# A change to a kernel

A Trainium2 kernel in Tile. Each change is traced through the code before it is run; then its result is given, and at the end why.

## The inputs

From the reference program:

~~~python
D_MODEL = 1024
BATCH = 1
SEQ = 2048
DEPTH = 1
DEC_BATCH = 1
DEC_SEQ = 32
PAST_LEN = 2048
CHUNK = 64
PAST_CHUNKS = 8
BAND = PAST_CHUNKS * CHUNK
W_LRU = D_MODEL // 2
LRU_BLOCKS = 8
LRU_BLOCK = W_LRU // LRU_BLOCKS
CONV_W = 4
RG_C = 8.0
HEAD_DIM = 64
W_ATT = D_MODEL // 2
N_HEADS = W_ATT // HEAD_DIM
MAX_REL = 256
PLE_DIM = 256
EPS = 1e-6
NEG = -1e30
IN_WIDTH = 2 * W_LRU + 4 * W_ATT
SPLITS = [W_LRU, 2 * W_LRU, 2 * W_LRU + W_ATT, 2 * W_LRU + 2 * W_ATT, 2 * W_LRU + 3 * W_ATT]
kernel_name = 'hybrid_rglru_chunkband_stream_step'
_drawn_inputs = setup_inputs
def setup_inputs(seed: int = 0) -> dict:
    key = jax.random.key(seed)
    ks = jax.random.split(key, 32)
    nrm = lambda k, s, sc: jax.random.normal(k, s, jnp.float32) * sc
    keep_s = min(BAND, PAST_LEN)
    u = jax.random.uniform(ks[20], (DEPTH, W_LRU), jnp.float32, 0.9, 0.999) ** (1.0 / RG_C)
    return {
        'x_prompt': nrm(ks[0], (BATCH, SEQ, D_MODEL), 1.0),
        'x_sample': nrm(ks[1], (DEC_BATCH, DEC_SEQ, D_MODEL), 1.0),
        'p_prompt': nrm(ks[2], (DEPTH, BATCH, SEQ, PLE_DIM), 1.0),
        'p_sample': nrm(ks[3], (DEPTH, DEC_BATCH, DEC_SEQ, PLE_DIM), 1.0),
        'cache_k': nrm(ks[4], (DEPTH, DEC_BATCH, keep_s, N_HEADS, HEAD_DIM), 1.0),
        'cache_v': nrm(ks[5], (DEPTH, DEC_BATCH, keep_s, N_HEADS, HEAD_DIM), 1.0),
        'state_conv': nrm(ks[6], (DEPTH, DEC_BATCH, CONV_W - 1, W_LRU), 1.0),
        'state_lru': nrm(ks[7], (DEPTH, DEC_BATCH, W_LRU), 0.5),
        'norm_g': 1.0 + nrm(ks[8], (DEPTH, D_MODEL), 0.01),
        'w_in': nrm(ks[9], (DEPTH, D_MODEL, IN_WIDTH), D_MODEL ** -0.5),
        'conv_w': nrm(ks[10], (DEPTH, CONV_W, W_LRU), CONV_W ** -0.5),
        'conv_b': nrm(ks[11], (DEPTH, W_LRU), 0.01),
        'gate_a_w': nrm(ks[12], (DEPTH, LRU_BLOCKS, LRU_BLOCK, LRU_BLOCK), LRU_BLOCK ** -0.5),
        'gate_a_b': nrm(ks[13], (DEPTH, W_LRU), 0.01),
        'gate_x_w': nrm(ks[14], (DEPTH, LRU_BLOCKS, LRU_BLOCK, LRU_BLOCK), LRU_BLOCK ** -0.5),
        'gate_x_b': nrm(ks[15], (DEPTH, W_LRU), 0.01),
        'lru_lambda': jnp.log(u / (1.0 - u)),
        'q_norm_g': 1.0 + nrm(ks[16], (DEPTH, HEAD_DIM), 0.01),
        'k_norm_g': 1.0 + nrm(ks[17], (DEPTH, HEAD_DIM), 0.01),
        'rel_bias': nrm(ks[18], (DEPTH, 2 * MAX_REL + 1, N_HEADS), 0.1),
        'w_out': nrm(ks[19], (DEPTH, W_LRU + W_ATT, D_MODEL), (W_LRU + W_ATT) ** -0.5),
        'ple_norm_g': 1.0 + nrm(ks[21], (DEPTH, D_MODEL), 0.01),
        'w_ple_gate': nrm(ks[22], (DEPTH, D_MODEL, D_MODEL), D_MODEL ** -0.5),
        'w_ple_proj': nrm(ks[23], (DEPTH, PLE_DIM, D_MODEL), PLE_DIM ** -0.5),
    }
def setup_inputs(seed=0):
    import zlib
    import numpy as np
    out = dict(_drawn_inputs(seed))
    spreads = {}
    factors = {'cache_k': 2.861,
     'norm_g': 5.959,
     'gate_a_b': 53.511,
     'gate_x_b': 34.258,
     'q_norm_g': 8.0,
     'k_norm_g': 5.711,
     'rel_bias': 8.0,
     'ple_norm_g': 64.0,
     'conv_b': 6.633}
    for name, (base, spread) in spreads.items():
        noise = np.random.default_rng([zlib.crc32(name.encode()), seed]).standard_normal(out[name].shape)
        drawn = base * np.exp(spread * noise) if base else spread * noise
        out[name] = __import__('jax').numpy.asarray(drawn.astype(out[name].dtype))
    for name, factor in factors.items():
        out[name] = (out[name] * factor).astype(out[name].dtype)
    return out
~~~

## The kernel

This version passes the check below. Parts that the changes do not touch are left out, as marked.

~~~python
import math
from contextlib import ExitStack, nullcontext
import concourse.bass as bass
import concourse.tile as tile
from concourse import mybir
from concourse._compat import with_exitstack
F32 = mybir.dt.float32
F16 = mybir.dt.float16
BF16 = mybir.dt.bfloat16
U32 = mybir.dt.uint32
AF = mybir.ActivationFunctionType
OP = mybir.AluOpType
AX = mybir.AxisListType
PSUM = bass.MemoryType.PSUM
DRAM = bass.MemoryType.DRAM
D = 1024
SEQ = 2048
NS = 32
NT = SEQ // 128
CW = 256
NCH = SEQ // CW
H = 8
HD = 64
# ... lines 24 to 26 left out
SAMPLE = -1
LAG, SP = 5, 3
@with_exitstack
def hybrid_layer(
# ... lines 31 to 34 left out
    cols, gains, rel_bias,
    y_prompt, y_sample, out_pk, out_pv, out_sk, out_sv, out_small,
):
    nc = tc.nc
    def pool(name, bufs=1, space=None, stack=ctx, side="left"):
        kw = dict(name=name, bufs=bufs)
        if space is not DRAM:
            kw["side"] = side
        if space is not None:
            kw["space"] = space
        if space is not DRAM:
            kw["reuse_waits"] = "tile"
        return stack.enter_context(tc.tile_pool(**kw))
    cp = pool("const")
    dp = pool("dram", space=DRAM)
    sm = pool("small", bufs=2)
    col = cp.tile([128, 64], F32, name="col")
    nc.sync.dma_start(col, cols)
    gq_b = cp.tile([128, HD], F32, name="gq_b")
    gk_b = cp.tile([128, HD], F32, name="gk_b")
    nc.sync.dma_start(gq_b, bass.AP(tensor=gains.tensor, offset=gains.offset, ap=[[0, 128], [1, HD]]))
    nc.sync.dma_start(gk_b, bass.AP(tensor=gains.tensor, offset=gains.offset + HD, ap=[[0, 128], [1, HD]]))
    G, PG, CWT, CB, BA, BX, LAM, SCV, SLR = 0, 8, 16, 32, 36, 40, 44, 48, 60
# ... lines 58 to 61 left out
    def floor2(dst, src):
        nc.vector.tensor_scalar(dst, src, 1e-30, None, op0=OP.max)
        nc.vector.tensor_scalar(dst.bitcast(U32), dst.bitcast(U32), EXPMASK, None, op0=OP.bitwise_and)
    ident, ones = cp.tile([128, 128], BF16, name="ident"), cp.tile([128, 128], BF16, name="ones")
    nc.vector.memset(ones, 1.0)
    nc.gpsimd.affine_select(out=ident, in_=ones, compare_op=OP.is_equal, fill=0.0, base=0, pattern=[[-1, 128]],
                            channel_multiplier=1)
    def all_max(dst, src, after=None):
        p2 = sm.tile([128, 1], F32, tag="p2", name="p2")
# ... lines 71 to 77 stand in the diff
    def rstd(dst, ssq, mul, add, n=1):
        R = dst.shape[0]
        nc.gpsimd.tensor_scalar(dst, ssq, mul, add, op0=OP.mult, op1=OP.add)
        nc.gpsimd.tensor_tensor(dst, dst, pw[:R, :n], op=OP.pow)
    def absmax(dst, src):
        nc.vector.tensor_reduce(dst, src, axis=AX.X if len(src.shape) == 2 else AX.XY, op=OP.max,
                                apply_absolute_value=True)
# ... lines 85 to 87 left out
    mbL = c1("mbL", NCH + 1)
    u_q, u_k, u_v, u_g, u_pe, u_xl, u_gl = (c1(f"u{j}") for j in range(7))
    u_out, u_pg = ([c1(f"u{n}{j}") for j in range(2)] for n in ("o", "p"))
    e_q, e_k, ratC = (c1(f"e{j}") for j in range(3))
    scP, nscP, iscP, ratS, sS, mbS, mgq = (c1(f"s{j}") for j in range(7))
    gkq0, gkqP, gkS = (c1(f"gkq{j}", HD) for j in range(3))
    gqS = gkq0
    xT_s = cp.tile([128, 16, NS], F16, name="xT_s")
    hl_s = cp.tile([128, 2, 4, NS], F16, name="hl_s")
    def rows(i):
        return NS if i == SAMPLE else 128
    def spool(name, shape, dtype, sample):
        return [dp.tile(shape, dtype, name=f"{name}{t}") for t in range(NT)] + [dp.tile(sample, dtype, name=f"{name}s")]
    q_d = spool("qd", [128, 8, 128], F16, [128, 8, NS])
    kv_d = spool("kvd", [128, 2, 1024], F16, [128, 2, 1024])
# ... lines 103 to 109 stand in the diff
    we_d = dp.tile([128, 2, 2, 2, 512], F16, name="wed")
    def w_max(absums, after=None):
        m = sm.tile([128, 1], F32, tag="m", name="m")
        nc.vector.tensor_reduce(m, absums, axis=AX.X, op=OP.max)
        ma = sm.tile([128, 1], F32, tag="ma", name="ma")
        all_max(ma, m, after)
        return ma
    def w_factors(ma, gcol, gsrc, u, u_mul):
        mul = 2.0 ** 14
        if gcol is not None:
            nc.vector.tensor_scalar(ma, ma, gb[:, gcol:gcol + 1], None, op0=OP.mult)
            mul = 2.0 ** 13
        r = sm.tile([128, 1], F32, tag="r", name="r")
        nc.vector.reciprocal(r, ma)
        nc.vector.tensor_scalar(u, ma, u_mul / mul, None, op0=OP.mult)
        sg = sm.tile([128, 8], F32, tag="sg", name="sg")
        if gcol is not None:
            nc.vector.tensor_scalar(sg, col[:, gsrc:gsrc + 8], r, mul, op0=OP.mult, op1=OP.mult)
        else:
            nc.vector.tensor_scalar(sg[:, 0:1], r, mul, None, op0=OP.mult)
        return sg
    def split(hi, lo, src, s, hi_eng="pool"):
        if hi_eng == "pool":
            nc.gpsimd.tensor_scalar(hi, src, s, 1.0, op0=OP.mult, op1=OP.mult)
        elif hi_eng == "act":
            nc.scalar.activation(hi, src, AF.Copy, scale=s)
        else:
            nc.vector.tensor_scalar(hi, src, s, None, op0=OP.mult)
        nc.vector.scalar_tensor_tensor(lo, src, s, hi, op0=OP.mult, op1=OP.subtract)
    def T(tag, shape, dtype, bufs, p):
        return p.tile(shape, dtype, tag=tag, name=tag, bufs=bufs)
    def bc(v, R, n=HD):
        return v.unsqueeze(2).to_broadcast([R, v.shape[-1], n])
    def heads(t, R):
        return t[:R].rearrange("p (h d) -> p h d", h=H)
    def gain(g, R):
        return g[:R].unsqueeze(1).to_broadcast([R, H, HD])
    def products(ps, R, l, r, first, last):
        for j, (a, e) in enumerate(((0, 0), (0, 1), (1, 0))):
            if R == NS:
                m = nc.tensor.matmul(ps[j * NS:(j + 1) * NS], lhsT=l(a), rhs=r(e), start=first, stop=last)
            else:
                m = nc.tensor.matmul(ps[:R], lhsT=l(a), rhs=r(e), start=first and j == 0, stop=last and j == 2)
        return m
    def sum3(z, ps):
        nc.scalar.activation(z[:NS], ps[:NS], AF.Copy)
        for j in range(1, 3):
            nc.vector.tensor_tensor(z[:NS], ps[j * NS:(j + 1) * NS], z[:NS], op=OP.add)
    esr, esp, esl, es0 = ExitStack(), ExitStack(), ExitStack(), ExitStack()
    wp = pool("wbig", bufs=4, side="right")
    xtp = pool("xt", stack=esr, side="right")
    pv = pool("pv", stack=esr, side="right")
    pr = pool("pr", stack=esp, side="right")
    wlp = pool("wlp", stack=esl)
    lc = pool("lc", stack=esl)
# ... lines 165 to 172 stand in the diff
        all_max(gb[:, j:j + 1], gmax[:, j:j + 1])
    def Tp(tag, shape, dtype=F32, bufs=1):
        return (pv if tag in ("t512", "vTo", "ga") else pr).tile(shape, dtype, tag=tag, name=tag, bufs=bufs)
    xraw, xTa, xT = {}, {}, {}
    def load_x(i):
        x = Tp("x", [128, D], F32, 1)
        nc.sync.dma_start(x[:rows(i)], x_sample[0] if i == SAMPLE else x_prompt[0, i * 128:(i + 1) * 128, :])
        xraw[i] = x
    def prep_x(i):
        R, x = rows(i), xraw.pop(i)
        xn = Tp("xn", [128, 2, D], F16)
        ssq = sm.tile([128, 1], F32, tag="ssq", name="ssq")
        nc.scalar.activation(xn[:R, 0], x[:R], AF.Square, scale=2.0 ** -8, accum_out=ssq[:R])
        rs = sm.tile([128, 1], F32, tag="rs", name="rs")
        rstd(rs[:R], ssq[:R], 2.0 ** -14, EPS * 2.0 ** -20)
        split(xn[:R, 0], xn[:R, 1], x[:R], rs[:R])
        if i == SAMPLE:
            t = xT_s
        else:
            if i % 2 == 0:
                xT[i // 2] = T("xT", [128, 2, 16, 128], F16, 2, xtp)
# ... lines 194 to 196 left out
    wA = {b: wp.tile([128, 8, 2, 512], F16, tag="w", name=f"wA{b}") for b in (1, 0, 2, 3)}
    wl = [wlp.tile([128, 8, 2, 512], F16, name=f"wl{j}") for j in range(2)]
    wA[4], wA[5] = wl
    uA = {0: u_q, 1: u_k, 2: u_v, 3: u_g, 4: u_xl, 5: u_gl}
# ... lines 201 to 206 left out
    def prep_w_in(b, sts):
        a = sm.tile([128, 4], F32, tag="abs4", name="abs4")
        for j in range(4):
            junk = Tp("hlA", [128, D], BF16, 2)
            nc.scalar.activation(junk, sts[j].rearrange("p a b -> p (a b)"), AF.Abs, accum_out=a[:, j:j + 1])
        with tc.high_priority():
            ma = w_max(a)
            sg = w_factors(ma, 0, G, uA[b], 2.0 ** -10)
# ... lines 215 to 218 left out
    pj, last_mm = {}, []
    def proj(i, b):
        R = rows(i)
        ps = ps_p.tile([128, 512], F32, tag="p", name="psp")
# ... lines 223 to 225 left out
        if i == SAMPLE:
            z = Tp("t512", [128, 512], F32, 2)
            sum3(z, ps)
            ps = z
        pj[i, b] = ps
        POST[b](i)
    def head_norm(ps, R, mul, add):
        sq = Tp("t512", [128, 512], F32, 2)
        nc.scalar.activation(sq[:R], ps[:R], AF.Square)
        ssq = sm.tile([128, H], F32, tag="ssqh", name="ssqh")
        nc.vector.tensor_reduce(ssq[:R], heads(sq, R), axis=AX.X, op=OP.add)
        f = sm.tile([128, H], F32, tag="fh", name="fh")
        rstd(f[:R], ssq[:R], mul, add[:R], H)
        return f
    def post_k(i):
        R, ps = rows(i), pj.pop((i, 1))
        f = head_norm(ps, R, 2.0 ** -6, e_k)
        kf = Tp("t512", [128, 512], F32, 2)
        nc.vector.tensor_tensor(heads(kf, R), heads(ps, R), bc(f[:R], R), op=OP.mult)
        if i == SAMPLE or i >= NT - 4:
            ko = Tp("t512", [128, 512], F32, 2)
            nc.gpsimd.tensor_tensor(heads(ko, R), heads(kf, R), gain(gk_b, R), op=OP.mult)
            nc.sync.dma_start(out_sk if i == SAMPLE else out_pk[(i - NT + 4) * 128:(i - NT + 5) * 128, :], ko[:R])
        nc.gpsimd.tensor_tensor(heads(kf, R), heads(kf, R), gain(gkS if i == SAMPLE else gkqP, R), op=OP.mult)
        kN = Tp("kN", [128, H, 2, HD], F16)
        nc.scalar.activation(kN[:R, :, 0], heads(kf, R), AF.Copy)
        nc.vector.tensor_tensor(kN[:R, :, 1], heads(kf, R), kN[:R, :, 0], op=OP.subtract)
        t = Tp("kTo", [128, H, 128], F16, 1)
        nc.sync.dma_start_transpose(out=t[:, :, :R], in_=kN[:R].rearrange("p a b d -> p (a b d)"))
        nc.sync.dma_start(kv_d[i][:, 0, :H * R].rearrange("p (h n) -> p h n", h=H), t[:, :, :R])
    def post_q(i):
        R, ps = rows(i), pj.pop((i, 0))
        f = head_norm(ps, R, 2.0 ** -30, e_q)
        qf = Tp("t512", [128, 512], F32, 2)
        nc.vector.tensor_tensor(heads(qf, R), heads(ps, R), bc(f[:R], R), op=OP.mult)
        if i == SAMPLE:
            nc.gpsimd.tensor_tensor(heads(qf, R), heads(qf, R), gain(gqS, R), op=OP.mult)
        qN = Tp("qN", [128, 2, 512], F16)
        nc.scalar.activation(qN[:R, 0], qf[:R], AF.Copy)
        nc.gpsimd.tensor_tensor(qN[:R, 1], qf[:R], qN[:R, 0], op=OP.subtract)
        t = Tp("qTo", [128, 8, 128], F16, 1)
        nc.sync.dma_start_transpose(out=t[:, :, :R], in_=qN[:R].rearrange("p a b -> p (a b)"))
# ... lines 268 to 274 stand in the diff
            vo = Tp("t512", [128, 512], F32, 2)
            nc.scalar.activation(vo[:R], ps[:R], AF.Copy, scale=u_v[:R])
            nc.sync.dma_start(out_sv if i == SAMPLE else out_pv[(i - NT + 4) * 128:(i - NT + 5) * 128, :], vo[:R])
        nc.sync.dma_start(kv_d[i][:R, 1], t[:R].rearrange("p a b -> p (a b)"))
    def post_g(i):
        R, ps = rows(i), pj.pop((i, 3))
        sg = Tp("t512", [128, 512], F32, 2)
        t = Tp("ga", [128, 512], F32, 1)
        if i > 12:
            nc.scalar.activation(sg, ps, AF.Tanh, scale=u_g2)
            nc.vector.tensor_scalar(sg, sg, u_g2, u_g2, op0=OP.mult, op1=OP.add)
            nc.vector.tensor_tensor(t, ps, sg, op=OP.mult)
        else:
            nc.scalar.activation(sg[:R], ps[:R], AF.Sigmoid, scale=u_g[:R])
            nc.vector.scalar_tensor_tensor(t[:R], ps[:R], u_g[:R], sg[:R], op0=OP.mult, op1=OP.mult)
        nc.sync.dma_start(ga_d[i], t[:R])
    POST = {0: post_q, 1: post_k, 2: post_v, 3: post_g}
# ... lines 292 to 333 stand in the diff
                nc.vector.scalar_tensor_tensor(kN[:, :, 1], src, sS, kN[:, :, 0], op0=OP.mult, op1=OP.subtract)
# ... lines 335 to 398 stand in the diff
    def TC(name, shape, dtype=F32):
        return lc.tile(shape, dtype, name=name)
    gw, gwl = (TC(n, [128, 2, 4, 128], F16) for n in ("gw", "gwl"))
    sx, bxs, cl, bnd, ug = TC("sx", [128, 4]), TC("bxs", [128, 4]), TC("cl", [128, 4]), TC("bnd", [128, 2, 4]), TC("ug", [128, 1])
    small = TC("small", [128, 32])
    def lru_factors():
        g4 = stg_tile()
        gf = g4.rearrange("p a (b c) -> p a b c", b=4)
        for o in range(2):
            for t, src in enumerate((gate_a_w, gate_x_w)):
                e = t if o == 0 else 1 - t
                for d in range(2):
                    nc.sync.dma_start(gf[d * 64:(d + 1) * 64, o, :, e * 64:(e + 1) * 64],
                                      bass.AP(tensor=src.tensor, offset=src.offset + o * 4096,
                                              ap=[[64, 64], [8192, 4], [1, 64]]))
        xb, bd, sp_q, sp_p = (TC(n, [128, 4]) for n in ("xb", "bd", "spq", "spp"))
        nc.vector.tensor_reduce(xb, col[:, SCV:SCV + 12].rearrange("p (g k) -> p g k", k=3), axis=AX.X, op=OP.max,
                                apply_absolute_value=True)
        nc.vector.tensor_scalar(bd, xb, 0.0, 2.0 ** 35, op0=OP.mult, op1=OP.add)
        nc.vector.tensor_scalar(bd, bd, u_xl, None, op0=OP.mult)
        nc.vector.tensor_tensor(xb, xb, bd, op=OP.max)
        nc.vector.tensor_reduce(bd, col[:, CWT:CWT + 16].rearrange("p (k g) -> p g k", k=4), axis=AX.X, op=OP.add,
                                apply_absolute_value=True)
        nc.vector.tensor_tensor(bd, bd, xb, op=OP.mult)
        nc.vector.scalar_tensor_tensor(xb, col[:, CB:CB + 4], -1.0, col[:, CB:CB + 4], op0=OP.mult, op1=OP.max)
        nc.vector.tensor_tensor(bd, bd, xb, op=OP.add)
        floor2(bd, bd)
        nc.vector.reciprocal(sx, bd)
        nc.vector.tensor_scalar(sx, sx, 2.0 ** 14, None, op0=OP.mult)
        for o in range(2):
            for d in range(2):
                nc.scalar.activation(bnd[d * 64:(d + 1) * 64, o], bd[o * 64:(o + 1) * 64], AF.Copy)
            nc.scalar.activation(bxs[o * 64:(o + 1) * 64], col[(1 - o) * 64:(2 - o) * 64, BX:BX + 4], AF.Copy)
            nc.vector.tensor_tensor(gf[:, o], gf[:, o], bnd[:, o].unsqueeze(2).to_broadcast([128, 4, 128]), op=OP.mult)
        gm = sm.tile([128, 1], F32, tag="mm", name="gm")
        absmax(gm, g4)
        ga_ = sm.tile([128, 1], F32, tag="mma", name="gma")
# ... lines 436 to 444 left out
        nc.scalar.activation(sp_y, sp_y, AF.Exp, scale=-1.0)
# ... lines 446 to 450 left out
        for j in range(8, -1, -1):
            nc.vector.tensor_tensor(sp_p, sp_p, sp_q, op=OP.mult)
            nc.vector.tensor_scalar(sp_p, sp_p, 1.0 / (2 * j + 1), None, op0=OP.add)
        nc.vector.tensor_tensor(sp_p, sp_p, sp_z, op=OP.mult)
        nc.vector.tensor_scalar(sp_y, lam, -1.0, 0.0, op0=OP.mult, op1=OP.max)
        nc.vector.scalar_tensor_tensor(sp_p, sp_p, 2.0, sp_y, op0=OP.mult, op1=OP.add)
        nc.vector.tensor_scalar(cl, sp_p, -8.0, None, op0=OP.mult)
    C, hist, xs_l, hlast = {}, {}, {}, {}
    def bc4(a, n):
        return a.unsqueeze(2).to_broadcast([128, 4, n])
    def width(c):
        return NS if c == SAMPLE else CW
    def l_proj(c, g):
        n = width(c)
        pt = ps_x.tile([128, 2, CW], F32, tag="x", name="psx")
        for j in range(2):
            i = 0
            for k in range(8):
                for a, e in ((0, 0), (0, 1), (1, 0)):
                    if c == SAMPLE:
                        rhs, o = xT_s[:, e * 8 + k], pt[:, j, :n]
                    else:
                        rhs = xT[c][:, :, e * 8 + k, :]
                        o = pt[:, j].rearrange("p (a b) -> p a b", a=2)
                    m = nc.tensor.matmul(o, lhsT=wl[j][:, k, a, g * 128:(g + 1) * 128], rhs=rhs, start=i == 0, stop=i == 23)
                    i += 1
        last_mm[:] = [m]
        if g == 0:
            b = "s" if c == SAMPLE else ""
            C[c] = {k: TL(k + b, [128, 4, n if b else CW], F32, nb) for k, nb in (("i4", 1 if b else 2), ("sl4", 1 if b else 2))}
        xl = TL("xl", [128, CW + 3])
        if c == 0:
            nc.vector.memset(xl[:, 0:3], 0.0)
        elif c == SAMPLE:
            nc.vector.tensor_copy(xl[:, 0:3], col[:, SCV + 3 * g:SCV + 3 * g + 3])
        else:
# ... lines 487 to 493 stand in the diff
        if c != SAMPLE:
            hist[g] = hb
        xc = C[c]["i4"][:, g, :n]
        nc.gpsimd.tensor_scalar(xc, xl[:, 0:n], col[:, CWT + g:CWT + g + 1], col[:, CB + g:CB + g + 1],
                                op0=OP.mult, op1=OP.add)
        for k in range(1, 4):
            nc.vector.scalar_tensor_tensor(xc, xl[:, k:k + n], col[:, CWT + 4 * k + g:CWT + 4 * k + g + 1],
                                           xc, op0=OP.mult, op1=OP.add)
        l_split(c, g)
# ... lines 503 to 509 stand in the diff
            nc.vector.scalar_tensor_tensor(X[w, o, :n], xc[q], sx[q, g:g + 1], X[q, o, :n], op0=OP.mult,
                                           op1=OP.subtract)
        xs_l[c, g] = X
    def l_gates(c, g):
# ... lines 514 to 522 stand in the diff
            for o in range(2):
                for w in (gw, gwl):
                    nc.tensor.matmul(pt[:, o, :n], lhsT=w[:, o, g], rhs=X[:, o, :n], start=w is gw, stop=w is gwl)
        for o in range(2):
            q, w = slice(o * 64, o * 64 + 64), slice((1 - o) * 64, (2 - o) * 64)
            nc.scalar.activation(r[q], pt[q, o, :n], AF.Sigmoid, scale=ug[q], bias=col[q, BA + g:BA + g + 1])
            nc.scalar.activation(i[q], pt[w, o, :n], AF.Sigmoid, scale=ug[w], bias=bxs[w, g:g + 1])
# ... lines 530 to 554 stand in the diff
    def l_halves(c):
        n, t = width(c), C.pop(c)
        m, mb = t["sl4"][:, :, :n], mbL[:, c % (NCH + 1):][:, :1]
        all_max(mb, t["mm"], last_mm[0])
        s = sm.tile([128, 1], F32, tag="ms", name="ms")
        nc.vector.reciprocal(s, mb)
        nc.vector.tensor_scalar(s, s, 2.0 ** 14, None, op0=OP.mult)
        if c == SAMPLE:
            split(hl_s[:, 0], hl_s[:, 1], m, s)
            return
        hl = TL("hl", [128, 2, 2, 4, 128], F16)
        m = m.rearrange("p g (t w) -> p t g w", t=2)
        for j in range(2):
# ... lines 568 to 579 stand in the diff
        for _ in range(7):
            yield
        l_halves(c)
        yield
    def run(*gens):
        for g in gens:
            for _ in g:
                pass
    def staging():
        return [T("stw", [128, 2, 512], F32, 8, st0) for _ in range(4)]
    def norm_eps(u, e, m):
        nc.vector.tensor_tensor(e, u, u, op=OP.mult)
        nc.vector.reciprocal(e, e)
# ... lines 593 to 595 left out
    load_w_in(1, stg[1])
    with tc.issue_after(prep_x(0).ins):
        load_x(1)
        stg[0] = staging()
        load_w_in(0, stg[0])
        later = wl[1].rearrange("p k a n -> p (k a n)").bitcast(F32).rearrange("p (j k n) -> p j k n", j=4, k=2)
# ... lines 602 to 612 stand in the diff
    floor2(mbP, mgq)
    nc.vector.tensor_scalar(scP, mbP, 2.0 ** -26, None, op0=OP.mult)
    nc.vector.tensor_scalar(nscP, mbP, -(2.0 ** -26), None, op0=OP.mult)
    nc.vector.reciprocal(iscP, mbP)
    nc.vector.tensor_scalar(gkqP, gkq0, iscP, 2.0 ** 11, op0=OP.mult, op1=OP.mult)
    nc.vector.tensor_scalar(iscP, iscP, 2.0 ** 26, None, op0=OP.mult)
    norm_eps(u_k, e_k, 1.0)
    proj(0, 1)
    prep_x(1)
    load_x(2)
    prep_w_in(0, stg[0])
    norm_eps(u_q, e_q, 2.0 ** -24)
    proj(1, 1)
    stg[4] = staging()
    load_w_in(4, stg[4])
# ... lines 628 to 642 left out
    last_w = load_w_in(3, stg[3])
    prep_w_in(5, stg[5])
    proj(3, 1)
    with tc.issue_after(last_w.ins):
# ... lines 647 to 651 left out
    lt.append(pool("lt", stack=esl))
# ... lines 653 to 672 left out
    for c in range(2, NCH - 2):
        steps = [(i, b) for i in (2 * c, 2 * c + 1) for b in (1, 0, 2, 3)]
        lp, ls = ls, l_steps(c - 1)
        for n, (i, b) in enumerate(steps):
            next(ls, None)
            proj(i, b)
            next(ls, None)
# ... lines 680 to 686 stand in the diff
                prep_x(SAMPLE)
            if c == SP and 4 <= n < 8:
                proj(SAMPLE, (1, 0, 2, 3)[n - 4])
            if c == SP + 1:
                next(lss, None)
                next(lss, None)
            x_pair(n, c + 1)
    c = NCH - 2
    def dense(lp, ls, steps):
        for t in steps:
            next(ls, None)
            if t is not None:
# ... lines 699 to 703 left out
    for _ in bg:
        pass
    for _ in lss:
# ... lines 707 to 742 left out
    bp = pool("bias")
    qp = pool("qp")
    at = pool("at")
    ch = pool("ch")
    ao = pool("ao")
    ol = pool("ol")
    ps_s = pool("ps_s", bufs=2, space=PSUM)
    ps_o = pool("ps_o", bufs=1, space=PSUM)
    units, acc, sums = {}, {}, {}
    kv, qT, sgT, nkv = {}, {}, {}, [0]
    def load_kv(key):
        first = nkv[0] % 6 == 0
        nkv[0] += 1
        t = kv[key] = T("kv", [128, 2, 1024], F16, 1 if first else 5, qp if first else at)
        src = kc_d[key[1]] if isinstance(key, tuple) else kv_d[key]
        if key == SAMPLE:
            nc.sync.dma_start(t[:, 0, :H * NS], src[:, 0, :H * NS])
            nc.sync.dma_start(t[:NS, 1], src[:NS, 1])
        else:
            nc.sync.dma_start(t, src)
    def k_of(key):
        return kv[key][:, 0, :H * (NS if key == SAMPLE else 128)].rearrange("p (h n) -> p h n", h=H)
    def v_of(key):
        return kv[key][:, 1].rearrange("p (e n) -> p e n", e=2)
    def load_q(i):
        t = T("qT", [128, 2, 8, 128], F16, 2, qp)
        for r in range(2):
            if i == SAMPLE:
                for e in range(2):
                    nc.sync.dma_start(t[r * 64:(r + 1) * 64, e, :, :NS], q_d[i][e * 64:(e + 1) * 64])
            else:
                nc.sync.dma_start(t[r * 64:(r + 1) * 64], q_d[i].rearrange("(e d) j n -> d e j n", e=2))
        qT[i] = t
    def load_sg(i):
        sgT[i] = T("ga", [128, 512], F32, 1, ao)
        nc.sync.dma_start(sgT[i][:rows(i)], ga_d[i])
    bias = T("bias", [128, H, 640], F32, 1, bp)
# ... lines 780 to 786 stand in the diff
        if i == SAMPLE:
            return [(("c", j), 128) for j in range(4)] + [(SAMPLE, NS)]
        return [(j, 128) for j in range(max(0, i - 4), i + 1)]
# ... lines 790 to 796 stand in the diff
        return [tuple(u + p + 2 * j for j in range(m)) for u in range(0, H, 2 * m) for p in range(2)]
    def unit_parts(i, u):
        hs, W = unit_heads(i)[u], 128 * (min(i, 4) + 1)
        if i == SAMPLE:
            return [(h, NS, slice(j * NS, (j + 1) * NS), 0) for j, h in enumerate(hs)], 512 + NS, 640
        return [(h, 128, slice(0, 128), j * W) for j, h in enumerate(hs)], W, W * len(hs)
    def u_scores(i, u):
        ks = keys_of(i)
        ps = ps_s.tile([128, 640], F32, tag="s", name="pss")
        q = qT[i]
        parts, W, WP = unit_parts(i, u)
        for together in [parts] if i == SAMPLE else [[p] for p in parts]:
            for j, (key, n) in enumerate(ks):
                k = k_of(key)
                for a in range(2):
                    for h, R, rw, c0 in together:
                        c = slice(c0 + j * 128, c0 + j * 128 + n)
                        last_mm[0] = nc.tensor.matmul(ps[rw, c], lhsT=q[:, h % 2, a * 4 + h // 2, :R], rhs=k[:, h, :n],
                                         start=a == 0, stop=a == 1)
        m = 1 if i == SAMPLE else len(parts)
        mx = sm.tile([128, m], F32, tag=f"mx{m}", name="mx", bufs=3)
        if i == SAMPLE:
            S = biasS[u]
            nc.vector.scalar_tensor_tensor(S[:, :W], ps[:, :W], ratS, S[:, :W], op0=OP.mult, op1=OP.add)
            nc.vector.tensor_reduce(mx, S[:, :W], axis=AX.X, op=OP.max)
        else:
            S = T("S", [128, 640], F32, 3, ch)
            for j, (h, _, _, c0) in enumerate(parts):
                nc.vector.tensor_tensor_reduce(out=S[:, c0:c0 + W], in0=ps[:, c0:c0 + W], in1=bias[:, h, 640 - W:],
                                               op0=OP.add, op1=OP.max, scale=1.0, scalar=-3e38, accum_out=mx[:, j:j + 1])
        nb = sm.tile([128, m], F32, tag=f"nb{m}", name="nb", bufs=3)
        nc.vector.tensor_scalar(nb, mx, nscP, LN1024, op0=OP.mult, op1=OP.add)
        for j in range(m):
            e, c0 = (u, 0) if i == SAMPLE else parts[j][0::3]
            nc.scalar.activation(S[:, c0:c0 + W], S[:, c0:c0 + W], AF.Exp, bias=nb[:, j:j + 1], scale=scP,
                                 accum_out=sums[i][:, e:e + 1])
        units[i, u] = S
    def u_split(i, u):
        P = units[i, u]
        parts, W, WP = unit_parts(i, u)
        W = W if i == SAMPLE else WP
        hl = T("Phl", [128, 1280], F16, 3, ch)
# ... lines 839 to 849 left out
    def u_pv(i, u):
        t, ks = units.pop((i, u)), keys_of(i)
        nk = len(ks)
        parts, _, WP = unit_parts(i, u)
        if u == 0:
            acc[i] = ps_o.tile([128, 512], F32, tag="o", name="pso")
            if i == SAMPLE:
                acc["cache"] = ps.tile([128, 512], F32, tag="o", name="psc")
        for together in [parts] if i == SAMPLE else [[p] for p in parts]:
            for j, (key, n) in enumerate(ks):
                v = v_of(key)
                o = acc["cache"] if i == SAMPLE and j < 4 else acc[i]
                first = j == 0 or (i == SAMPLE and j == 4)
# ... lines 863 to 880 left out
    S = {}
    def a_out(i):
        R, o = rows(i), acc.pop(i)
# ... lines 884 to 889 left out
            nc.vector.scalar_tensor_tensor(a2, acc.pop("cache")[:, :2 * HD], ratC, a2, op0=OP.mult, op1=OP.add)
# ... lines 891 to 900 left out
        S[i] = {"A": halves(at_, R, mb, "A", 512, ao, 2), "mb": mb}
    def o_load(i):
        R, s = rows(i), S.setdefault(("o", i), {})
# ... lines 904 to 918 left out
    def o_out(i):
        R, s = rows(i), S["o", i]
# ... lines 921 to 925 left out
        h, L = s["h"], s["L"]
        for j in (1, 0):
            for half in range(2):
                w = wO[f"o{half}"]
                c = slice(half * 512, half * 512 + 512)
                pt = ps.tile([128, 512], F32, tag="o", name="psu")
# ... lines 932 to 934 left out
                if i == SAMPLE:
                    z = T("gt", [128, 512], F32, 3, ot)
                    sum3(z, pt)
                    pt = z
# ... lines 939 to 950 left out
    def o_gate(i):
        R, s = rows(i), S.pop(("o", i))
        end = i == SAMPLE
        for c0, W in ((0, 512), (512, 512)):
            half, c, o = c0 // 512, slice(c0, c0 + W), slice(c0 % 512, c0 % 512 + W)
# ... lines 956 to 991 left out
    slots = [(i, u) for i in range(NT) for u in range(len(unit_heads(i)))]
# ... lines 993 to 1003 left out
    for n, (i, u) in enumerate(slots):
# ... lines 1005 to 1018 left out
        elif fl is None:
            esr.close()
            wgp, ot = pool("wgp", side="right"), pool("ot", side="right")
            ps = pool("ps", bufs=3, space=PSUM, side="right")
# ... lines 1023 to 1027 left out
        else:
            ready = 8 * sum(1 for m in done if n - m >= 3) - used[0]
# ... lines 1030 to 1050 left out
    for _ in range(4):
# ... lines 1052 to 1056 left out
    for _ in range(4):
# ... lines 1058 to 1060 left out
    for _ in fl:
# ... lines 1062 to 1101 left out
~~~

## The check

Each version is built for the chip and then run in the instruction-level simulator with its race detector on. The run must end, and the outputs must be finite and agree with the reference within bounds. A version can fail by a data race, a semaphore race, a deadlock, NaN or inf, wrong values, a read of memory that it has not written, or a refusal by the build. The simulator fills memory that was never written with NaN and refuses most reads of bytes that still belong to an earlier tile. Tile gives a tile its slot at its first write; tiles of one tag take their slots in the order in which the code first writes them, while other ready work may be reordered; a deadlock over slots is found when the kernel is built. The race detector takes semaphore waits and drains, with what follows from them, as order. Queue order serves between TensorE's matmuls and transposes, except in the row-tile case below; on another engine it does not order a compute instruction's write after an earlier compute instruction's read, whatever the distance. It also counts as data races, when nothing orders them, two engines on one PSUM bank and 32-partition quadrant, reads included; two matmuls from different row tiles of one tiling mode into one bank and quadrant; and two Pool instructions in which different Q7 cores both read or both write the same 16 partitions, the cores being counted from each operand's start partition. A wait on an engine's compute instruction covers its earlier compute instructions. Most reads of SBUF or PSUM bytes last written under another tensor's name are refused, padding included.

## Change 1, to the kernel above

~~~diff
--- before.py
+++ after.py
@@ -71,7 +71,7 @@
         floor2(p2, src)
         dg = sm.tile([128, 128], BF16, tag="dg", name="dg", bufs=1)
         nc.vector.tensor_scalar(dg, ident, p2, None, op0=OP.mult)
-        ps = ps_m.tile([128, 128], F32, tag="m", name="psm")
+        ps = ps_g.tile([128, 2, CW], F32, tag="g", name="psm").rearrange("p a b -> p (a b)")[:, :128]
         with tc.issue_after(after.ins) if after else nullcontext():
             nc.tensor.matmul(ps, lhsT=ones, rhs=dg, start=True, stop=True)
         nc.vector.tensor_reduce(dst, ps, axis=AX.X, op=OP.max)
@@ -103,7 +103,6 @@
     ga_d = spool("gad", [128, 512], F32, [NS, 512])
     hl_d = [dp.tile([128, 2, 4, 128], F16, name=f"hld{t}") for t in range(NT)]
     kc_d = [dp.tile([128, 2, 1024], F16, name=f"kcd{j}") for j in range(4)]
-    bias_d = dp.tile([128, H, 640], F32, name="biasd")
     att_s = dp.tile([NS, 512], F32, name="attds")
     wo_d = [dp.tile([128, 8, 2, 512], F16, name=f"wod{j}") for j in range(2)]
     wg_d = [dp.tile([128, 8, 2, 512], F16, name=f"wgd{j}") for j in range(2)]
@@ -165,8 +164,7 @@
     st0 = pool("st0", stack=es0)
     ps_p = pool("ps_p", bufs=3, space=PSUM, stack=esr, side="right")
     ps_x = pool("ps_x", bufs=3, space=PSUM, stack=esl)
-    ps_g = pool("ps_g", bufs=1, space=PSUM, stack=esl)
-    ps_m = pool("ps_m", bufs=1, space=PSUM, stack=esl)
+    ps_g = pool("ps_g", bufs=2, space=PSUM, stack=esl)
     absmax(gmax[:, 0:1], col[:, G:G + 8])
     absmax(gmax[:, 1:2], col[:, PG:PG + 8])
     for j in range(2):
@@ -268,7 +266,7 @@
         nc.sync.dma_start(q_d[i], t[:, :, :R])
     def post_v(i):
         R, ps = rows(i), pj.pop((i, 2))
-        t = Tp("vTo", [128, 2, 512], F16, 2)
+        t = Tp("vTo", [128, 2, 512], F16, 1)
         nc.scalar.activation(t[:R, 0], ps[:R], AF.Copy, scale=2.0 ** -20)
         nc.vector.scalar_tensor_tensor(t[:R, 1], ps[:R], 2.0 ** -20, t[:R, 0], op0=OP.mult, op1=OP.subtract)
         if i == SAMPLE or i >= NT - 4:
@@ -292,42 +290,38 @@
     def stg_tile():
         return T("stg", [128, 2, 512], F32, 3, pr)
     def background():
-        def load(src):
-            st = stg_tile()
-            nc.sync.dma_start(st, src)
-            return st
+        st8 = {}
         def cache(src, j):
             return src[0, 0, j * 256:(j + 1) * 256].rearrange("(t p) h d -> p t (h d)", p=128)
-        def bound(src):
-            m = sm.tile([128, 2], F32, tag="ckm", name="ckm")
-            for j in range(2):
-                with tc.issue_after(last_w.ins):
-                    st = load(cache(src, j))
-                yield
-                absmax(m[:, j:j + 1], st)
+        def first(n):
+            st8["m"] = sm.tile([128, n], F32, tag=f"bgm{n}", name="bgm")
+        def part_max(j):
+            def f(st):
+                if j == 0:
+                    first(2)
+                absmax(st8["m"][:, j:j + 1], st)
+            return f
+        def cache_max(_):
+            m = st8["m"]
             nc.vector.tensor_tensor(m[:, 0:1], m[:, 0:1], m[:, 1:2], op=OP.max)
-            a = sm.tile([128, 1], F32, tag="cka", name="cka")
-            for _ in range(4):
-                yield
+            a = st8["a"] = sm.tile([128, 1], F32, tag="cka", name="cka")
             all_max(a, m[:, 0:1], last_mm[0])
-            return a
-        m = yield from bound(cache_k)
-        absmax(mgq, gk_b)
-        nc.vector.scalar_tensor_tensor(m, mgq, 8.0, m, op0=OP.mult, op1=OP.max)
-        floor2(mbS, m)
-        nc.vector.reciprocal(sS, mbS)
-        nc.vector.tensor_scalar(sS, sS, 2.0 ** 14, None, op0=OP.mult)
-        nc.vector.tensor_scalar(gkS, gk_b, sS, None, op0=OP.mult)
-        absmax(mgq, gq_b)
-        floor2(mgq, mgq)
-        nc.vector.tensor_scalar(ratS, mbS, 2.0 ** -28, iscP, op0=OP.mult, op1=OP.mult)
-        nc.vector.tensor_tensor(ratS, ratS, mgq, op=OP.mult)
-        nc.vector.reciprocal(mgq, mgq)
-        nc.vector.tensor_scalar(gqS, gq_b, mgq, 0.5, op0=OP.mult, op1=OP.mult)
-        for j in range(2):
-            st = load(cache(cache_k, j))
-            yield
-            for d in range(2):
+        def k_factors(_):
+            m = st8["a"]
+            absmax(mgq, gk_b)
+            nc.vector.scalar_tensor_tensor(m, mgq, 8.0, m, op0=OP.mult, op1=OP.max)
+            floor2(mbS, m)
+            nc.vector.reciprocal(sS, mbS)
+            nc.vector.tensor_scalar(sS, sS, 2.0 ** 14, None, op0=OP.mult)
+            nc.vector.tensor_scalar(gkS, gk_b, sS, None, op0=OP.mult)
+            absmax(mgq, gq_b)
+            floor2(mgq, mgq)
+            nc.vector.tensor_scalar(ratS, mbS, 2.0 ** -28, iscP, op0=OP.mult, op1=OP.mult)
+            nc.vector.tensor_tensor(ratS, ratS, mgq, op=OP.mult)
+            nc.vector.reciprocal(mgq, mgq)
+            nc.vector.tensor_scalar(gqS, gq_b, mgq, 0.5, op0=OP.mult, op1=OP.mult)
+        def k_half(j, d):
+            def f(st):
                 src = st[:, d].rearrange("p (h d) -> p h d", h=H)
                 kN = Tp("kN", [128, H, 2, HD], F16)
                 nc.scalar.activation(kN[:, :, 0], src, AF.Copy, scale=sS)
@@ -335,64 +329,80 @@
                 t = Tp("kTo", [128, H, 128], F16, 1)
                 nc.sync.dma_start_transpose(out=t, in_=kN.rearrange("p a b d -> p (a b d)"))
                 nc.sync.dma_start(kc_d[2 * j + d][:, 0], t.rearrange("p a b -> p (a b)"))
-                yield
-        m = yield from bound(cache_v)
+            return f
         mbV, sV = c1("mbV"), c1("sV")
-        nc.vector.tensor_copy(mbV, m)
-        nc.vector.reciprocal(sV, mbV)
-        nc.vector.tensor_scalar(sV, sV, 2.0 ** 14, None, op0=OP.mult)
-        nc.vector.reciprocal(ratC, u_v)
-        nc.vector.tensor_scalar(ratC, ratC, mbV, 2.0 ** -34, op0=OP.mult, op1=OP.mult)
-        for j in range(2):
-            st = load(cache(cache_v, j))
-            yield
-            for d in range(2):
-                t = Tp("vTo", [128, 2, 512], F16, 2)
+        def v_factors(_):
+            nc.vector.tensor_copy(mbV, st8["a"])
+            nc.vector.reciprocal(sV, mbV)
+            nc.vector.tensor_scalar(sV, sV, 2.0 ** 14, None, op0=OP.mult)
+            nc.vector.reciprocal(ratC, u_v)
+            nc.vector.tensor_scalar(ratC, ratC, mbV, 2.0 ** -34, op0=OP.mult, op1=OP.mult)
+        def v_half(j, d):
+            def f(st):
+                t = Tp("vTo", [128, 2, 512], F16, 1)
                 split(t[:, 0], t[:, 1], st[:, d], sV)
                 nc.sync.dma_start(kc_d[2 * j + d][:, 1], t.rearrange("p a b -> p (a b)"))
-                yield
-        for h in range(H):
-            bq = stg_tile().rearrange("p a b -> p (a b)")[:, :384]
-            nc.sync.dma_start(bq, bass.AP(tensor=ext_d.tensor, offset=ext_d.offset + 511 * h, ap=[[1, 128], [1, 384]]))
-            yield
-            b = stg_tile().rearrange("p a b -> p (a b)")[:, :640]
-            nc.gpsimd.tensor_scalar(b[:, 256:], bq[:, ::-1], iscP, 1.0, op0=OP.mult, op1=OP.mult)
-            nc.scalar.activation(b[:, 0:256], b[:, 256:257].to_broadcast([128, 256]), AF.Copy)
-            nc.gpsimd.memset(b[0:64, 576:640], -1e30)
-            nc.gpsimd.memset(b[64:128, 0:64], -1e30)
-            nc.sync.dma_start(bias_d[:, h], b)
+            return f
+        def w_part(j):
+            def f(st):
+                if j == 0:
+                    first(4)
+                junk = Tp("hlA", [128, D], BF16, 2)
+                nc.scalar.activation(junk, st.rearrange("p a b -> p (a b)"), AF.Abs, accum_out=st8["m"][:, j:j + 1])
+            return f
+        def w_bound(n):
+            def f(_):
+                st8["a"] = w_max(st8["m"][:, :n], last_mm[0])
+            return f
+        def w_scale(u, gcol, gsrc, um):
+            def f(_):
+                st8["sg"] = w_factors(st8["a"], gcol, gsrc, u, um)
+            return f
+        def w_half(dst, k0, k, gcol):
+            def f(st):
+                sg = st8["sg"]
+                hl = Tp("hlA", [128, 2, 512], F16, 2)
+                s = sg[:, k0 + k:k0 + k + 1] if gcol is not None else sg[:, 0:1]
+                split(hl[:, 0], hl[:, 1], st[:, k], s)
+                nc.sync.dma_start(dst[:, k], hl)
+            return f
         def block(src, dst, n):
             c = slice(n * 512, n * 512 + 512)
             return [(src[k * 256:(k + 1) * 256, c], dst[:, 2 * k:2 * k + 2], 2 * k) for k in range(4)]
+        def ext_load(_):
+            st8["ext"] = Tp("hlA", [128, D], BF16, 2).bitcast(F32)[:H, :384]
+            nc.sync.dma_start(st8["ext"], rel_bias[:, 129:513])
+        def ext_store(_):
+            e = stg_tile().rearrange("p a b -> p (a b)")[:H, :767]
+            nc.vector.tensor_scalar(e[:, 383:767], st8["ext"][:, ::-1], iscP[:H], None, op0=OP.mult)
+            nc.vector.tensor_copy(e[:, 0:383], e[:, 383:384].to_broadcast([H, 383]))
+            nc.sync.dma_start(ext_d, e.unsqueeze(1).to_broadcast([H, 128, 767]))
+        pause = [(None, ())] * 4
+        items = [(None, (ext_load,))] + pause + [(None, (ext_store,))]
+        for src, factors, half in ((cache_k, k_factors, k_half), (cache_v, v_factors, v_half)):
+            items += [(cache(src, j), (part_max(j),)) for j in range(2)] + pause
+            items += [(None, (cache_max, factors))]
+            items += [(cache(src, j), (half(j, 0), half(j, 1))) for j in range(2)]
         jobs = [(u_out[n], None, 0, 1.0, block(w_out[0], wo_d[n], n)) for n in range(2)]
         jobs += [(u_pg[n], 1, PG, 2.0 ** -11, block(w_ple_gate[0], wg_d[n], n)) for n in range(2)]
         jobs.append((u_pe, None, 0, 0.5, [(w_ple_proj[0, :, n * 512:(n + 1) * 512], we_d[:, n], 0) for n in range(2)]))
         for u, gcol, gsrc, um, parts in jobs:
-            a = sm.tile([128, 4], F32, tag="absT", name="absT")
-            def get(src):
-                return load(src.rearrange("(k p) n -> p k n", p=128))
-            nxt = get(parts[0][0])
-            for j in range(len(parts)):
-                st = nxt
-                nxt = get(parts[(j + 1) % len(parts)][0])
+            srcs = [src.rearrange("(k p) n -> p k n", p=128) for src, _, _ in parts]
+            items += [(src, (w_part(j),)) for j, src in enumerate(srcs)] + pause
+            items += [(None, (w_bound(len(parts)), w_scale(u, gcol, gsrc, um)))]
+            items += [(srcs[j], [w_half(dst, k0, k, gcol) for k in range(2)]) for j, (_, dst, k0) in enumerate(parts)]
+        todo, ready = [n for n, (src, _) in enumerate(items) if src is not None], {}
+        for n, (src, fs) in enumerate(items):
+            while todo and len(ready) < 2:
+                m = todo.pop(0)
+                ready[m] = stg_tile()
+                with tc.issue_after(last_w.ins) if m < 2 else nullcontext():
+                    nc.sync.dma_start(ready[m], items[m][0])
+            st = ready.pop(n, None)
+            for f in fs or (None,):
                 yield
-                junk = Tp("hlA", [128, D], BF16, 2)
-                nc.scalar.activation(junk, st.rearrange("p a b -> p (a b)"), AF.Abs, accum_out=a[:, j:j + 1])
-            for _ in range(4):
-                yield
-            ma = w_max(a[:, :len(parts)], last_mm[0])
-            yield
-            sg = w_factors(ma, gcol, gsrc, u, um)
-            for j, (_, dst, k0) in enumerate(parts):
-                st = nxt
-                if j + 1 < len(parts):
-                    nxt = get(parts[j + 1][0])
-                yield
-                for k in range(2):
-                    hl = Tp("hlA", [128, 2, 512], F16, 2)
-                    s = sg[:, k0 + k:k0 + k + 1] if gcol is not None else sg[:, 0:1]
-                    split(hl[:, 0], hl[:, 1], st[:, k], s)
-                    nc.sync.dma_start(dst[:, k], hl)
+                if f is not None:
+                    f(st)
     lt = []
     def TL(tag, shape, dtype=F32, bufs=1):
         return lt[0].tile(shape, dtype, tag=tag, name=tag, bufs=bufs)
@@ -487,7 +497,9 @@
             nc.vector.tensor_copy(xl[:, 0:3], hist[g])
         nc.scalar.activation(xl[:, 3:3 + n], pt[:, 0, :n], AF.Copy, scale=u_xl)
         z = C[c]["sl4"][:, g, :n]
-        nc.scalar.activation(z, pt[:, 1, :n], AF.Copy, scale=u_gl)
+        zs = TL("zs", [128, CW])[:, :n]
+        nc.scalar.activation(zs, pt[:, 1, :n], AF.Sigmoid, scale=u_gl)
+        nc.vector.scalar_tensor_tensor(z, pt[:, 1, :n], u_gl, zs, op0=OP.mult, op1=OP.mult)
         hb = small[:, (16 if c == SAMPLE else 0) + 3 * g:][:, :3] if c in (SAMPLE, NCH - 1) else \
             sm.tile([128, 3], F32, tag=f"hist{g}", name=f"hist{g}")
         nc.vector.tensor_copy(hb, xl[:, n:n + 3])
@@ -503,7 +515,7 @@
     def l_split(c, g):
         n = width(c)
         xc = C[c]["i4"][:, g, :n]
-        X = TL("X", [128, 2, CW], F16, 3)
+        X = TL("Xs", [128, 2, NS], F16, 4) if c == SAMPLE else TL("X", [128, 2, CW], F16, 4)
         for o in range(2):
             q, w = slice(o * 64, o * 64 + 64), slice((1 - o) * 64, (2 - o) * 64)
             nc.scalar.activation(X[q, o, :n], xc[q], AF.Copy, scale=sx[q, g:g + 1])
@@ -514,9 +526,9 @@
         n = width(c)
         if g == 0:
             b = "s" if c == SAMPLE else ""
-            for k in ("r4", "th4", "sq4"):
-                C[c][k] = TL(k + b, [128, 4, n if b else CW])
-        r, xc, i = (C[c][k][:, g, :n] for k in ("r4", "i4", "th4"))
+            C[c]["r4"] = TL("r4" + b, [128, 4, n if b else CW], F32, 1 if b else 2)
+        r, xc = (C[c][k][:, g, :n] for k in ("r4", "i4"))
+        i = TL("ig", [128, CW], F32, 2)[:, :n]
         X = xs_l.pop((c, g))
         pt = ps_g.tile([128, 2, CW], F32, tag="g", name="psg")
         with tc.issue_after(last_mm[0].ins):
@@ -530,25 +542,27 @@
         nc.gpsimd.tensor_tensor(xc, i, xc, op=OP.mult)
     def l_tail(c):
         n, t = width(c), C[c]
-        r, u, th, z, sq = (t[k][:, :, :n] for k in ("r4", "i4", "th4", "sl4", "sq4"))
+        r, u, z = (t[k][:, :, :n] for k in ("r4", "i4", "sl4"))
+        th = TL("th4", [128, 4, CW])[:, :, :n]
         nc.vector.tensor_tensor(r, r, bc4(cl, n), op=OP.mult)
         nc.scalar.activation(th, r, AF.Tanh, scale=-1.0)
-        nc.scalar.activation(sq, r, AF.Exp, scale=2.0)
+        for g in (0, 2):
+            sq = TL("sq2", [128, 2, CW])[:, :, :n]
+            nc.scalar.activation(sq, r[:, g:g + 2], AF.Exp, scale=2.0)
+            nc.vector.scalar_tensor_tensor(th[:, g:g + 2], sq, 1.0, th[:, g:g + 2], op0=OP.add, op1=OP.mult)
         nc.scalar.activation(r, r, AF.Exp)
-        nc.vector.scalar_tensor_tensor(th, sq, 1.0, th, op0=OP.add, op1=OP.mult)
         nc.scalar.activation(th, th, AF.Sqrt)
-        nc.scalar.activation(sq, z, AF.Sigmoid)
         nc.vector.tensor_tensor(th, th, u, op=OP.mult)
-        nc.gpsimd.tensor_tensor(z, z, sq, op=OP.mult)
         for g in range(4):
-            init = 0.0 if c == 0 else col[:, SLR + g:SLR + g + 1] if c == SAMPLE else hlast[g]
+            init = 0.0 if c == 0 else col[:, SLR + g:SLR + g + 1] if c == SAMPLE else hlast[0][:, g:g + 1]
             h = t["i4"][:, g, :n]
             nc.vector.tensor_tensor_scan(h, t["r4"][:, g, :n], th[:, g], init, op0=OP.mult, op1=OP.add)
-            if c != SAMPLE:
-                hlast[g] = h[:, n - 1:n]
             if c in (SAMPLE, NCH - 1):
                 o = (28 if c == SAMPLE else 12) + g
                 nc.vector.tensor_copy(small[:, o:o + 1], h[:, n - 1:n])
+        if c != SAMPLE:
+            hlast[0] = sm.tile([128, 4], F32, tag="hlast", name="hlast")
+            nc.vector.tensor_copy(hlast[0], t["i4"][:, :, n - 1])
         nc.vector.tensor_tensor(z, t["i4"][:, :, :n], z, op=OP.mult)
         t["mm"] = sm.tile([128, 1], F32, tag="mm", name="mm")
         absmax(t["mm"], z)
@@ -568,12 +582,13 @@
             split(hl[:, j, 0], hl[:, j, 1], m[:, j], s)
             (nc.scalar if c == NCH - 1 else nc.sync).dma_start(hl_d[2 * c + j], hl[:, j])
     def l_steps(c):
-        for g in range(5):
+        late = 1 if c >= NCH - 2 else 2
+        for g in range(4 + late):
             if g < 4:
                 l_proj(c, g)
             yield
-            if g:
-                l_gates(c, g - 1)
+            if g >= late:
+                l_gates(c, g - late)
             yield
         yield
         l_tail(c)
@@ -602,11 +617,10 @@
         stg[2] = [later[:, j] for j in range(4)]
         load_w_in(2, stg[2])
     prep_w_in(1, stg[1])
-    ext = T("stw", [128, 2, 512], F32, 8, st0).rearrange("p a b -> p (a b)")[:H, :511]
-    nc.sync.dma_start(ext[:, 0:384], rel_bias[:, 129:513])
-    nc.vector.tensor_copy(ext[:, 384:511], ext[:, 383:384].to_broadcast([H, 127]))
-    ext_d = dp.tile([H, 511], F32, name="ext_d")
-    nc.sync.dma_start(ext_d, ext)
+    ext_d = dp.tile([H, 128, 767], F32, name="ext_d")
+    def bias_rows(h, R, W, n=1):
+        ap = [[766, R], [128 * 767, n], [1, W]] if n > 1 else [[766, R], [1, W]]
+        return bass.AP(tensor=ext_d.tensor, offset=ext_d.offset + 128 * 767 * h + 127, ap=ap)
     nc.vector.tensor_tensor(gkq0, gq_b, gk_b, op=OP.mult)
     absmax(mgq, gkq0)
     mbP = c1("mbP")
@@ -680,7 +694,7 @@
             next(lp, None)
             if c == 2:
                 next(lp, None)
-            for _ in range(3):
+            for _ in range(4 if n % 3 == 0 else 3):
                 next(bg, None)
             if c == SP and n == 0:
                 load_x(SAMPLE)
@@ -780,7 +794,9 @@
     load_q(0)
     load_kv(0)
     for h in range(0, H, 2):
-        nc.sync.dma_start(bias[:, h:h + 2], bias_d[:, h:h + 2])
+        nc.sync.dma_start(bias[:, h:h + 2], bias_rows(h, 128, 640, 2))
+        nc.gpsimd.memset(bias[0:64, h:h + 2, 576:640], -1e30)
+        nc.gpsimd.memset(bias[64:128, h:h + 2, 0:64], -1e30)
     load_kv(1)
     wO = {"o0": load_w(wo_d[0], "o0")}
     def keys_of(i):
@@ -790,7 +806,7 @@
     def s_bias(u):
         S = T("S", [128, 640], F32, 3, ch)
         for j in range(4):
-            nc.sync.dma_start(S[j * NS:(j + 1) * NS, :512 + NS], bias_d[:NS, 2 * j + u, :512 + NS])
+            nc.sync.dma_start(S[j * NS:(j + 1) * NS, :512 + NS], bias_rows(2 * j + u, NS, 512 + NS))
         return S
     def unit_heads(i):
         m = {SAMPLE: 4, 1: 2}.get(i, 1)
~~~

### Trace

1. Hunks in order.
- `all_max`: its PSUM tile moves from tag "m" to tag "g", as a 128-column view of a [128, 2, 256] F32 tile.
- `bias_d` is dropped. `ps_m` is dropped and `ps_g` gets 2 bufs.
- "vTo" goes to 1 buf.
- `background` becomes an item list with a two-deep prefetch on "stg" and a `st8` dict. It has new tags "bgm2" and "bgm4", and "hlA" also carries the bias rows.
- `l_proj` applies SiLU early through "zs". `l_split` has "X" at 4 bufs and "Xs". `l_gates` has "r4" at 2 bufs and "ig".
- `l_tail` has "th4", "sq2" and an `hlast` tile. `l_steps` gets `late`.
- `ext_d` becomes [8, 128, 767], read by `bias_rows`. The bg rate is 3 or 4 per slot. The bias is loaded straight from `ext_d` and then masked; `s_bias` reads `bias_rows`.

2. PSUM space. Each tile is one 2 KiB bank. Before: 3 + 3 + 1 + 1 = 8 banks. After: `ps_p` 3 + `ps_x` 3 + `ps_g` 2 = 8. The matmul writes 128 columns with start=True and `tensor_reduce` reads those same 128, so no unwritten column is read. A start flag clears the bits of its own bank only, and each live "g" tile has its own bank.

3. Can sharing tag "g" deadlock? Slots go in code order. A `psg` tile is released by the two Sigmoid activations per half, which write "r4" and "ig". A `psm` tile is released by its `tensor_reduce`. `issue_after` names `last_mm[0]`, a matmul earlier in the code. A cycle would need an early "g" tile whose release depends on something written later. The candidate is `psg` of chunk c+1 waiting for an "r4" slot held by chunk c. "r4" now has 2 slots, so chunk c+1 does not wait for the tail of chunk c. No cycle shows.

4. "X" with `late = 2`. `l_proj(g)` runs at next number 2g+1 and `l_gates(g-2)` at 2g+2. X0, X1 and X2 are written before gates 0, so three are live against 4 slots. At c == 2 chunk 0, as `lp`, overlaps chunk 1, and the line `next(lp, None)` is doubled. How far chunk 0 has come is in left-out lines. As an example, with 8 steps done, X2 and X3 are live, then X0 of chunk 1 makes three, then steps 9 and 10 consume X2. For the sample, "Xs" is separate, three live against 4. No excess shows in the printed lines.

5. Order of the tails. With late = 2 the loop has 12 yields and one follows, so `l_tail` runs at next 14. A steady chunk gets 16 nexts per c, so the tail lands at n = 6, before the next chunk starts. Then `lp` gives 8 more for the delayed `l_halves`; 14 + 7 is 21, at most 24. "sl4" and "i4" have 2 slots and chunk c+2 starts only after that. The dense part is left out; the final chunks use `late = 1`, the old spacing.

6. `hlast`. For c = 0 init is 0.0. The new tile is made after the four scans and copied from `t["i4"][:, :, n - 1]`, shape [128, 4]. Chunk 1 reads `hlast[0][:, g:g + 1]`. SAMPLE neither reads nor replaces it. The copy comes before any later chunk reads, and "hlast" has 2 slots, so its writer does not touch the tile the scans just read. The in-place product goes into z, not into "i4", so the copied value is h.

7. Gate arithmetic. Old: z = u·p, times Sigmoid(z). New: `zs` = Sigmoid(u_gl·p), z = (p·u_gl)·zs. Same value. The vector operation has one PSUM input and one SBUF tensor, which is legal. ScalarE and VectorE both read this `pt` bank, and Tile's tracker orders same-bank pairs of two engines. In `l_tail` the in-place `Exp` on r comes after both "sq2" reads of r and the Tanh; each half of `th` gets (sq + 1)·tanh before Sqrt. "sq2" [128, 2, 256] fits `r[:, g:g + 2]`.

8. Prefetch. Items 0 to 5 are ext_load, four pauses, ext_store; the first sources are items 6 and 7. `if m < 2` compares the item index, so it is never true and the ordering behind `last_w` disappears. Is that data order? The edge was NoSync, a queue placement only; the loads read inputs and write fresh "stg" tiles. It alters timing, not values.
Slots: loads 6 and 7 take two, `ext_store` the third. At item 7, item 6 has been popped and reduced, so the next load takes its slot. At most two ready plus one current are live, which is 3.

9. `st8` lifetimes. `first(2)` at j = 0, `cache_max` reads both columns. `first(4)` also serves the two-part job, with `m[:, :2]`. "ma" is consumed by `w_scale` one yield later, "sg" lasts until the next `w_factors`. The closures take j, d, k, k0, dst and gcol as arguments, so no late binding. `ratC` is written in `v_factors` after `u_v`.

10. Are `gkS` and `gqS` written before `proj(SAMPLE, 1)` at c = 3, n = 4? `k_factors` runs at bg next 15 (6 + 2 + 4 + 1 + 1, plus its own start). By then the loop alone has given 27 + 17 = 44. Closed.

11. Bias rows. "hlA" of 1024 BF16 is 512 F32, so 384 fits. `e[:, 383:767]` is the reversed 384 values times `iscP`; columns 0 to 382 copy column 383. `bias_rows` for partition p, column w reads flat 127 + 766p + w, which is row p, column 127 − p + w. At p = 127, w = 0 that is column 0; at p = 0, w = 639 column 766. Neither leaves its row. For w = 256 + y, column 383 + y − p gives old `ext` index 383 − y + p, clamped to the last value when p > y, as the old padding did. The final flat index per head is 127 + 97282 + 639 = 98048, below 98176.

12. Masks. The two memsets cover `[0:64, 576:640]` and `[64:128, 0:64]`, as before, overlapping bytes the DMA wrote; Tile tracks that write-after-write. GpSimd writes SBUF only. For the sample, partitions 0 to 31 and columns 0 to 543 met neither mask before.

13. `ext_d` store. The source is 8 partitions, step 0 count 128, then 767; a repeated source is allowed by the Trainium skill's DMA rules, and the destination names each element once. Readers come after `for _ in bg`, and the dependency is tracked on the DRAM tile. `ext_d` is assigned in setup code, while the generator body uses `last_w`, assigned later still.

14. SBUF. In `lt`, "th4", "sq4" and "r4" with sample twins plus X were about 16.5 KiB; now about 22 KiB, less 2 KiB for "vTo". The total cannot be formed from the printed lines.

15. Weighing. Nothing certain was found. The riskiest new access is the diagonal read of `ext_d`, closed by `ap = [[766, R], ...]` with offset 127. What remains is space in the left pool and the hidden interleave of chunk 0 and of the last chunks. The forecast is a pass.

Verdict before the run: it passes the check (chance of passing: 76 in 100).

### Result

The version passed the check. It also gave the right result on a Trainium2 chip.

## Why change 1 passed

A near version deadlocked:

~~~text
DeadlockException: Deadlock detected!
Tile xl_5795 (needed by I-5796, InstTensorCopy from kernel.py::489) is waiting for a slot of tag 'xl' (without tag= or offset=, a tile's tag is its name) of pool 'lt' (bufs=1); all of that tag's slots are held by xl_5729.
Tile i4_5727 (needed by I-5737, InstTensorScalarPtr from kernel.py::501) is waiting for a slot of tag 'i4' (without tag= or offset=, a tile's tag is its name) of pool 'lt' (bufs=2); all of that tag's slots are held by i4_4448, i4_5201.
Tile psx_6140 (needed by I-6141, InstMatmult from kernel.py::477) is waiting for a slot of tag 'x' of pool 'ps_x' (bufs=3); all of that tag's slots are held by psx_5746, psx_5835, psx_5956.
[cut]
~~~

From that version to this one (the hunks that bear on the fault; 3 others are left out):

~~~diff
--- before.py
+++ after.py
@@ -547,12 +555,13 @@
         nc.vector.tensor_tensor(th, th, u, op=OP.mult)
         for g in range(4):
-            init = 0.0 if c == 0 else col[:, SLR + g:SLR + g + 1] if c == SAMPLE else hlast[g]
+            init = 0.0 if c == 0 else col[:, SLR + g:SLR + g + 1] if c == SAMPLE else hlast[0][:, g:g + 1]
             h = t["i4"][:, g, :n]
             nc.vector.tensor_tensor_scan(h, t["r4"][:, g, :n], th[:, g], init, op0=OP.mult, op1=OP.add)
-            if c != SAMPLE:
-                hlast[g] = h[:, n - 1:n]
             if c in (SAMPLE, NCH - 1):
                 o = (28 if c == SAMPLE else 12) + g
                 nc.vector.tensor_copy(small[:, o:o + 1], h[:, n - 1:n])
+        if c != SAMPLE:
+            hlast[0] = sm.tile([128, 4], F32, tag="hlast", name="hlast")
+            nc.vector.tensor_copy(hlast[0], t["i4"][:, :, n - 1])
         nc.vector.tensor_tensor(z, t["i4"][:, :, :n], z, op=OP.mult)
         t["mm"] = sm.tile([128, 1], F32, tag="mm", name="mm")
~~~

The delicate place is the state carried between chunks. `hlast[0] = sm.tile([128, 4], ...)`, filled from `t["i4"][:, :, n - 1]`, gives the next chunk a small copy. The wait for an "i4" slot therefore no longer includes the next chunk's scan.

The near version kept `hlast[g] = h[:, n - 1:n]`, a view of "i4". Its tile stayed held until the following chunk's `tensor_tensor_scan` had read it. The message shows i4_4448 and i4_5201 filling both slots while i4_5727 waits. I-5737, which needs i4_5727, is likely the convolution that reads xl_5729. That would keep xl_5795 waiting and in turn the three "x" banks that psx_6140 needs. A scan that itself needs work waiting for i4_5727 would close the ring. That last link is likely, but which work it is does not show: the message is cut, and the interleaving of the final chunks is not printed.

The deciding rule, a slot is free only after every reader of its tile, comes from the checker's slot rule and the message. The old kernel had the same view and two "i4" slots. Its `l_gates(c, g - 1)` spacing likely protected it (not run).

The trace in hindsight. The forecast was right. Step 6 reached the deciding lines, but closed them only for values: "the copied value is h". It did not say that the copy ends the hold on "i4", which is what the near run turns on. Step 5 counted two "i4" slots without listing the next chunk's scan as a reader under the old view. The result settles the doubts of steps 3, 5 and 14: no slot cycle, and the space fits. Steps 4, 5 and 14 rested on left-out lines, namely chunk 0's progress, the last chunks' interleaving and the pool total.

To carry over. When a change makes successive chunks overlap differently, list for each double-buffered tile its last reader, including views kept in a Python variable for the next chunk. Check that this reader can run before the tile two chunks later needs its slot.
